# A change to a kernel

A Trainium2 kernel in Tile. Each change is traced through the code before it is run; then its result is given, and at the end why.

## The inputs

From the reference program:

~~~python
D_MODEL = 1024
BATCH = 1
SEQ = 256
DEPTH = 1
HEAD_DIM = 64
HEADS_DIFF = 4
HEADS_MOBA = 8
N_HEADS_TOTAL = HEADS_DIFF + HEADS_MOBA
DIFF_WIDTH = HEADS_DIFF * 2 * HEAD_DIM
MOBA_WIDTH = HEADS_MOBA * HEAD_DIM
MIX_WIDTH = DIFF_WIDTH + MOBA_WIDTH
IN_PROJ_WIDTH = 3 * MIX_WIDTH
DIFF_Q_BLOCK = 128
MOBA_BLOCK = 256
MOBA_TOPK = 3
MOBA_Q_CHUNK = 16
NUM_BUCKETS = 32
MAX_DISTANCE = 2048
N_GROUPS = 4
EXPERTS_PER_GROUP = 8
N_EXPERTS = N_GROUPS * EXPERTS_PER_GROUP
EXPERTS_PER_TOKEN = 2
EXPERT_HIDDEN = 256
DISPATCH_CHUNK = 256
RMS_EPS = 1e-6
NEG_INF = -1e30
kernel_name = 'hybrid_diffattn_moba_hier_moe'
_drawn_inputs = setup_inputs
def setup_inputs(seed: int = 0) -> dict:
    key = jax.random.key(seed)
    ks = jax.random.split(key, 20)
    f32 = jnp.float32
    def nrm(k, shape, scale):
        return jax.random.normal(k, shape, f32) * scale
    def gain(k, shape):
        return 1.0 + 0.05 * jax.random.normal(k, shape, f32)
    return {
        'x': nrm(ks[0], (BATCH, SEQ, D_MODEL), 1.0),
        'norm1_g': gain(ks[1], (DEPTH, D_MODEL)),
        'w_in': nrm(ks[2], (DEPTH, D_MODEL, IN_PROJ_WIDTH), D_MODEL ** -0.5),
        'diff_q_g': gain(ks[3], (DEPTH, HEAD_DIM)),
        'diff_k_g': gain(ks[4], (DEPTH, HEAD_DIM)),
        'lambda_q1': nrm(ks[5], (DEPTH, HEAD_DIM), 0.1),
        'lambda_k1': nrm(ks[6], (DEPTH, HEAD_DIM), 0.1),
        'lambda_q2': nrm(ks[7], (DEPTH, HEAD_DIM), 0.1),
        'lambda_k2': nrm(ks[8], (DEPTH, HEAD_DIM), 0.1),
        'diff_sub_g': gain(ks[9], (DEPTH, 2 * HEAD_DIM)),
        'moba_q_g': gain(ks[10], (DEPTH, HEAD_DIM)),
        'moba_k_g': gain(ks[11], (DEPTH, HEAD_DIM)),
        'rel_bias': nrm(ks[12], (NUM_BUCKETS, N_HEADS_TOTAL), 0.5),
        'w_out': nrm(ks[13], (DEPTH, MIX_WIDTH, D_MODEL), MIX_WIDTH ** -0.5),
        'norm2_g': gain(ks[14], (DEPTH, D_MODEL)),
        'router_group': nrm(ks[15], (DEPTH, D_MODEL, N_GROUPS), D_MODEL ** -0.5),
        'router_expert': nrm(ks[16], (DEPTH, N_GROUPS, D_MODEL, EXPERTS_PER_GROUP), D_MODEL ** -0.5),
        'w_gate': nrm(ks[17], (DEPTH, N_EXPERTS, D_MODEL, EXPERT_HIDDEN), D_MODEL ** -0.5),
        'w_up': nrm(ks[18], (DEPTH, N_EXPERTS, D_MODEL, EXPERT_HIDDEN), D_MODEL ** -0.5),
        'w_down': nrm(ks[19], (DEPTH, N_EXPERTS, EXPERT_HIDDEN, D_MODEL), EXPERT_HIDDEN ** -0.5),
    }
def setup_inputs(seed=0):
    import zlib
    import numpy as np
    out = dict(_drawn_inputs(seed))
    spreads = {}
    factors = {'lambda_q1': 8.0, 'moba_q_g': 3.675, 'moba_k_g': 3.434}
    for name, (base, spread) in spreads.items():
        noise = np.random.default_rng([zlib.crc32(name.encode()), seed]).standard_normal(out[name].shape)
        drawn = base * np.exp(spread * noise) if base else spread * noise
        out[name] = __import__('jax').numpy.asarray(drawn.astype(out[name].dtype))
    for name, factor in factors.items():
        out[name] = (out[name] * factor).astype(out[name].dtype)
    return out
~~~

## The kernel

This version passes the check below. Parts that the changes do not touch are left out, as marked.

~~~python
from contextlib import ExitStack
import numpy as np
import concourse.bass as bass
import concourse.tile as tile
from concourse import mybir
from concourse._compat import with_exitstack
F32 = mybir.dt.float32
F32R = mybir.dt.float32r
BF16 = mybir.dt.bfloat16
I32 = mybir.dt.int32
U32 = mybir.dt.uint32
AF = mybir.ActivationFunctionType
ALU = mybir.AluOpType
AX = mybir.AxisListType
PSUM = bass.MemoryType.PSUM
DRAM = bass.MemoryType.DRAM
P = 128
S = 256
D = 1024
NC = S // P
KC = D // P
HD = 64
E = 32
HID = 256
CAP = 32
EPS = 1e-6
LAMBDA_INIT = 0.8 - 0.6 * float(np.exp(-0.3 * 0))
RING = 16
SPLIT = 4
LATE, LATE2 = 4, 2
SLOTS = RING + LATE + LATE2
CUTS = (0,256,512,768,896,1024)
OVER_E = 28
OVER_AT = 16 + 3 * OVER_E + 2
A_COLS = {}
# ... lines 36 to 40 left out
A_KEPT = A_COLS["lam"][0]
NB = 384
@with_exitstack
def hybrid_layer_kernel(ctx: ExitStack, tc: tile.TileContext, x, w_in, w_out, w_gate, w_up, w_down, smalls, relb, out):
    nc = tc.nc
    ring = ctx.enter_context(tc.tile_pool(name="ring", bufs=RING))
    per = ctx.enter_context(tc.tile_pool(name="per", bufs=1))
    tiny = ctx.enter_context(tc.tile_pool(name="tiny", bufs=4))
    dram = ctx.enter_context(tc.tile_pool(name="dram", bufs=1, space=DRAM))
    sm = per.tile([P, A_KEPT], F32, name="sm")
    x2 = per.tile([P, NC, D], F32, name="x2")
    rstd = per.tile([P, NC], F32, name="rstd")
    neglam = per.tile([P, 1], F32, name="neglam")
    def col(name, i=None):
        a, b = A_COLS[name]
        return sm[:, a:b] if i is None else sm[:, a + i : a + i + 1]
    ident = col("ident")
# ... lines 58 to 62 left out
    zeros = per.tile([P, P], BF16, name="zeros")
    nc.vector.memset(zeros, 0.0)
    def rows4(w, r0, c0):
        return w[r0 : r0 + 512, c0 : c0 + 512].rearrange("(k p) f -> p k f", p=P)
# ... lines 67 to 84 left out
    tiles = []
# ... lines 86 to 90 left out
    def home(j):
        if j >= 16 + SLOTS:
            return home(j - SLOTS)
        if LATE0 <= j < LATE0 + LATE:
            return "late"
        return "late2" if j >= 16 + RING + LATE else "ring"
    def fill(i, limit=len(units)):
        while len(tiles) < limit:
            j = len(tiles)
            h = home(j)
            if h not in pools:
                return
            cap = size[h] - (3 if h == "ring" and OVER_AT - RING <= i < OVER_AT else 0)
            if len(used[h]) >= cap and used[h][len(used[h]) - cap] >= i:
                return
            src, k, parts = units[j]
            t = pools[h].tile([P, 2048], F32, name=f"u{j}", tag=h)
            tv = t.rearrange("p (k f) -> p k f", k=k)
            for q in range(parts):
                if j == 0:
                    ks = slice(q * k // parts, (q + 1) * k // parts)
                    nc.sync.dma_start(tv[:, ks], src[:, ks])
                    if q == 0:
                        nc.sync.dma_start(x2[:, 1, :], x[P:, :])
                elif j < len(units) - 1:
                    nc.sync.dma_start(tv, src)
                else:
                    for a, b in zip(CUTS, CUTS[1:]):
                        nc.sync.dma_start(tv[:, :, a:b], src[:, :, a:b])
            tiles.append(t)
            used[h].append(j)
    def unit(i):
        fill(i, max(i + 1, early["units"]))
        return tiles[i]
    def rms_scale(ss, n, width, out_ap):
        v = tiny.tile([P, width], F32, name="rv", tag="rv")
        nc.vector.tensor_scalar(v, ss, 1.0 / n, EPS, op0=ALU.mult, op1=ALU.add)
        y0 = tiny.tile([P, width], F32, name="ry", tag="ry")
        nc.scalar.activation(y0, v, AF.Ln)
        nc.scalar.activation(y0, y0, AF.Exp, scale=-0.5)
        t = tiny.tile([P, width], F32, name="rt", tag="rt")
        nc.vector.tensor_tensor(t, y0, y0, op=ALU.mult)
        nc.vector.tensor_tensor(t, t, v, op=ALU.mult)
        nc.vector.tensor_scalar(t, t, -0.5, 1.5, op0=ALU.mult, op1=ALU.add)
        nc.vector.tensor_tensor(out_ap, y0, t, op=ALU.mult)
    mix = ExitStack()
    pm = mix.enter_context(tc.tile_pool(name="pm", bufs=1, side="right"))
    ps = ctx.enter_context(tc.tile_pool(name="ps", bufs=2, space=PSUM))
    with ExitStack() as att:
        pd = att.enter_context(tc.tile_pool(name="pd", bufs=1))
        pa = att.enter_context(tc.tile_pool(name="pa", bufs=1))
        pw = att.enter_context(tc.tile_pool(name="pw", bufs=2))
        xhs = [p.tile([P, KC // 2, S], F32R, name="xh") for p in (pd, pm)]
        xls = [p.tile([P, KC // 2, S], F32R, name="xl") for p in (pd, pm)]
        qT = pa.tile([P, 4, S], F32, name="qT")
        kT = pa.tile([P, 4, S], F32, name="kT")
        rb = pw.tile([33, 12 + NB], F32, name="rb", tag="bias", bufs=3)
        rsb = pw.tile([12, NB], F32, name="rsb", tag="bias", bufs=3)
        rdr = dram.tile([12, NB], F32, name="rdr")
        gks = tiny.tile([P, 2], F32, name="gks", tag="gks", bufs=1)
        gsub = tiny.tile([P, 1], F32, name="gsub", tag="gsub", bufs=1)
        state = {}
        def x_transposed(c):
            if c == 1:
                state["xg"] = pa.tile([P, KC, P], F32, name="xg", tag="vt")
            for q4 in range(2):
                pt = ps.tile([P, 512], F32, name="pt", tag="tr")
# ... lines 158 to 160 left out
                xg = pw.tile([P, 4, P], F32, name="xg", tag="qk", bufs=2) if c == 0 else state["xg"][:, q4 * 4 : q4 * 4 + 4, :]
# ... lines 162 to 168 left out
        def x_norm():
            for c in range(NC):
                sq = (qT if c == 0 else kT).rearrange("p h t -> p (h t)")
                ss = tiny.tile([P, 1], F32, name="ss", tag="ss")
                nc.scalar.activation(sq, x2[:, c, :], AF.Square, accum_out=ss)
                rms_scale(ss, D, 1, rstd[:, c : c + 1])
        def scalars():
            lsc = tiny.tile([P, HD], F32, name="lsc", tag="lsc", bufs=1)
            ls = tiny.tile([P, 2], F32, name="ls", tag="ls", bufs=1)
            for i in range(2):
                a = i * 2 * HD
                nc.vector.tensor_tensor(lsc, lam[:, a : a + HD], lam[:, a + HD : a + 2 * HD], op=ALU.mult)
                nc.vector.tensor_reduce(ls[:, i : i + 1], lsc, axis=AX.X, op=ALU.add)
            nc.scalar.activation(ls, ls, AF.Exp)
            nc.vector.scalar_tensor_tensor(neglam, ls[:, 1:2], -LAMBDA_INIT, ls[:, 0:1], op0=ALU.add, op1=ALU.subtract)
            nc.vector.scalar_tensor_tensor(gks, col("gq"), HD**-0.5, col("gk"), op0=ALU.mult, op1=ALU.mult)
            nc.vector.tensor_scalar(gsub, col("sub"), 1.0 - LAMBDA_INIT, None, op0=ALU.mult)
        def bias_table():
            pb = ps.tile([P, 512], F32, name="pb", tag="tr")
            nc.tensor.matmul(pb[:12, :NB], rb[:, :12], rb[:, 12:], start=True, stop=True)
            nc.vector.tensor_copy(rsb, pb[:12, :NB])
            nc.sync.dma_start(rdr, rsb)
        def bias_loads():
            state["bias"] = [bias_tile(h0, nc.sync) for h0 in (0, 2, 4)]
        def bias_tile(h0, eng):
            t = pw.tile([P, 2, 256], F32, name="bias", tag="bias", bufs=3)
            src = bass.AP(tensor=rdr.tensor, offset=rdr.offset + h0 * NB, ap=[[1, P], [NB, 2], [1, 256]])
            eng.dma_start(t, src)
            return t
        def stage(u, k):
            raw = unit(u)[:, k * 512 : (k + 1) * 512]
            hi = pm.tile([P, 512], F32R, name="hi", tag="hi", bufs=SPLIT)
            lo = pm.tile([P, 512], F32R, name="lo", tag="lo", bufs=SPLIT)
            nc.scalar.activation(hi, raw, AF.Copy)
            (nc.gpsimd if u * 4 + k in () else nc.vector).tensor_tensor(lo, raw, hi.bitcast(F32), op=ALU.subtract)
            return hi, lo
        def product_calls(hls, c, k0, first, last, pp, cols=slice(0, 512)):
            pp = pp[:, : cols.stop - cols.start]
            for kk, (hi, lo) in enumerate(hls):
                half, k = divmod(k0 + kk, KC // 2)
                ah = xhs[half][:, k, c * P : (c + 1) * P]
                al = xls[half][:, k, c * P : (c + 1) * P]
                for i, (a, w) in enumerate(((ah, hi), (al, hi), (ah, lo))):
                    yield lambda a=a, w=w, kk=kk, i=i: nc.tensor.matmul(
                        pp, a, w[:, cols], start=first and kk == 0 and i == 0, stop=last and kk == len(hls) - 1 and i == 2)
        def products(*args):
            for call in product_calls(*args):
                state["mm"] = call()
        def new_pp():
            return [ps.tile([P, 512], F32, name="pp", tag="pp") for _ in range(NC)]
        def post_qk(pps, g):
            ss = tiny.tile([P, NC, 8], F32, name="ssq", tag="ssq")
            raws = []
            for c in range(NC):
                raw = pw.tile([P, 8, HD], F32, name="qk", tag="qk", bufs=2)
# ... lines 224 to 228 left out
            for c in range(NC):
                sq = ps.tile([P, 512], F32, name="sq", tag="lg")
                nc.scalar.activation(sq, raws[c].rearrange("p h d -> p (h d)"), AF.Square)
                nc.vector.tensor_reduce(ss[:, c, :], sq.rearrange("p (h d) -> p h d", h=8), axis=AX.X, op=ALU.add)
            r = tiny.tile([P, NC, 8], F32, name="rq", tag="rq")
# ... lines 234 to 237 left out
        def heads_transposed(raws, dst, gscale):
            for c in range(NC):
                pt = ps.tile([P, 512], F32, name="pt", tag="tr")
                flat = raws[c].rearrange("p h d -> p (h d)")
                for j in range(4):
                    nc.tensor.transpose(pt[:, j * P : (j + 1) * P], flat[:, j * P : (j + 1) * P], ident)
                nc.scalar.activation(
                    dst[:, :, c * P : (c + 1) * P], pt.rearrange("p (j t) -> p j t", j=4), AF.Copy,
                    scale=1.0 if gscale is None else gscale)
        def post_v(pps):
            state["vt"] = dst = pa.tile([P, NC, 512], F32, name="vt", tag="vt")
            for c in range(NC):
                nc.scalar.activation(dst[:, c, :], pps[c], AF.Copy, scale=rstd[:, c : c + 1])
        def backward(ap):
            (ps_, pn), (_, n_) = ap.ap
            return bass.AP(tensor=ap.tensor, offset=ap.offset + n_ - 1, ap=[[ps_, pn], [-1, n_]])
        def step_a(g, hp):
            bt = state["bias"][hp // 2 if g == 0 else 2 + hp]
            lgs = [ps.tile([P, 512], F32, name="lg", tag="lg") for _ in range(2)]
            n = pw.tile([P, 2, 384], F32, name="n", tag="n", bufs=2)
            state[("n", g, hp)] = n
            for c in range(NC):
                nk = (c + 1) * P
                cs = slice(c * P, c * P + nk)
                for m in range(2):
                    r = slice(m * HD, (m + 1) * HD)
                    nc.tensor.matmul(lgs[m][:, cs], qT[r, hp, c * P : (c + 1) * P], kT[r, hp, :nk], start=True, stop=True)
            for c in range(NC):
                nk = (c + 1) * P
                cs = slice(c * P, c * P + nk)
                mn = tiny.tile([P, 2], F32, name="mn", tag="mn")
                s = tiny.tile([P, 2], F32, name="s", tag="s")
                for m in range(2):
                    nc.vector.tensor_tensor_reduce(
                        n[:, m, cs], lgs[m][:, cs], backward(bt[:, hp % 2 if g == 0 else m, :nk]), -1.0, 3.0e38,
                        op0=ALU.add, op1=ALU.min, accum_out=mn[:, m : m + 1])
                    nc.scalar.activation(n[:, m, cs], n[:, m, cs], AF.Exp, bias=mn[:, m : m + 1], scale=-1.0,
                                         accum_out=s[:, m : m + 1])
                rr = tiny.tile([P, 2], F32, name="rr", tag="rr")
# ... lines 277 to 280 left out
                else:
                    nc.vector.tensor_copy(state["rinv"][:, c, hp : hp + 1], rr[:, 0:1])
                    f = tiny.tile([P, 1], F32, name="f", tag="f")
                    nc.vector.scalar_tensor_tensor(f, s[:, 0:1], neglam, rr[:, 1:2], op0=ALU.mult, op1=ALU.mult)
                    nc.vector.scalar_tensor_tensor(n[:, 0, cs], n[:, 1, cs], f, n[:, 0, cs], op0=ALU.mult, op1=ALU.add)
        def step_b(g, hp):
            for m in range(1 if g == 0 else 2):
                pt = ps.tile([P, 512], F32, name="pt", tag="tr")
                for i in range(3):
                    nc.tensor.transpose(pt[:, i * P : (i + 1) * P], state[("n", g, hp)][:, m, i * P : (i + 1) * P], ident)
                w = pw.tile([P, 384], F32, name="wT", tag="wT", bufs=4)
                if m == 0:
                    nc.scalar.activation(w, pt[:, :384], AF.Copy)
                else:
                    nc.vector.tensor_copy(w, pt[:, :384])
                state[("wT", g, hp, m)] = w
        def step_c(g, hp):
            if g == 0:
                w, v, av = state[("wT", 0, hp, 0)], state["vt"], state["av"]
                lo = slice(hp * P, (hp + 1) * P)
                nc.tensor.matmul(av[0][:, lo], w[:, 0:P], v[:, 0, lo], start=True, stop=True)
                nc.tensor.matmul(av[1][:, lo], w[:, P : 2 * P], v[:, 0, lo], start=True, stop=False)
                nc.tensor.matmul(av[1][:, lo], w[:, 2 * P : 3 * P], v[:, 1, lo], start=False, stop=True)
                return
            at = ps.tile([P, 512], F32, name="at", tag="av")
            for kc in range(NC):
                for m in range(2):
                    w = state[("wT", 1, hp, m)]
                    f = hp * P + m * HD
                    nc.tensor.matmul(
                        at[m * HD : (m + 1) * HD, kc * P : S], state["vt"][:, kc, f : f + HD], w[:, kc * S : S + kc * P],
                        start=kc == 0, stop=kc == 1, tile_position=(0, m * HD))
            h, l = xhs[1][:, hp, :], xls[1][:, hp, :]
            nc.scalar.activation(h, at[:, :S], AF.Copy)
            nc.vector.tensor_tensor(l, at[:, :S], h.bitcast(F32), op=ALU.subtract)
        def begin():
            state["av"] = [ps.tile([P, 512], F32, name="av", tag="av") for _ in range(NC)]
            state["rinv"] = tiny.tile([P, NC, 4], F32, name="rinv", tag="rinv")
        def finish():
            r = state["rinv"]
            r2 = tiny.tile([P, NC, 4], F32, name="r2", tag="r2")
            ss = tiny.tile([P, NC, 4], F32, name="ssa", tag="ssa")
            yt = pa.tile([P, NC, 512], F32, name="y", tag="vt")
            state["y"] = ys = []
            for c in range(NC):
                y = yt[:, c, :].rearrange("p (h d) -> p h d", h=4)
                nc.vector.tensor_tensor(
                    y, state["av"][c].rearrange("p (h d) -> p h d", h=4),
                    r[:, c, :].unsqueeze(2).broadcast_to([P, 4, P]), op=ALU.mult)
                nc.scalar.activation(state["av"][c], y.rearrange("p h d -> p (h d)"), AF.Square)
                nc.vector.tensor_reduce(ss[:, c, :], state["av"][c].rearrange("p (h d) -> p h d", h=4), axis=AX.X, op=ALU.add)
                ys.append(y)
            rms_scale(ss.rearrange("p c h -> p (c h)"), 2 * HD, NC * 4, r2.rearrange("p c h -> p (c h)"))
            for c in range(NC):
                nc.vector.tensor_tensor(ys[c], ys[c], r2[:, c, :].unsqueeze(2).broadcast_to([P, 4, P]), op=ALU.mult)
        def transposed():
            for c in range(NC):
                flat = state["y"][c].rearrange("p h d -> p (h d)")
                pt = ps.tile([P, 512], F32, name="pt", tag="tr")
                for j in range(4):
                    nc.tensor.transpose(pt[:, j * P : (j + 1) * P], flat[:, j * P : (j + 1) * P], ident)
                pv = pt.rearrange("p (j t) -> p j t", j=4)
                h = xhs[0][:, :, c * P : (c + 1) * P]
                l = xls[0][:, :, c * P : (c + 1) * P]
                nc.scalar.activation(h, pv, AF.Copy, scale=gsub)
                nc.vector.scalar_tensor_tensor(l, pv, gsub, h.bitcast(F32), op0=ALU.mult, op1=ALU.subtract)
        def keep_warm(n):
            t = ps.tile([P, 512], F32, name="warm", tag="av")
            for _ in range(n):
                nc.tensor.matmul(t, zeros, zeros.unsqueeze(1).broadcast_to([P, 4, P]), start=True, stop=True)
        keep_warm(8)
        x_transposed(0)
# ... lines 353 to 357 left out
        lam = pw.tile([P, 2, 384], F32, name="n", tag="n", bufs=2).rearrange("p m t -> p (m t)")[:, : 4 * HD]
        nc.sync.dma_start(lam, smalls[:, A_KEPT : A_KEPT + 4 * HD])
        def all_units():
            early["units"] = len(units)
        def attention(g, hp):
            return lambda: step_a(g, hp), lambda: step_b(g, hp), lambda: step_c(g, hp)
        (a0, b0, c0), (a1, b1, c1), (a2, b2, c2), (a3, b3, c3) = [attention(0, hp) for hp in range(4)]
        (d0, e0, f0), (d1, e1, f1), (d2, e2, f2), (d3, e3, f3) = [attention(1, hp) for hp in range(4)]
        def more_bias():
            state["bias"].append(bias_tile(2 * len(state["bias"]), nc.gpsimd))
        todo = {
            (0, 1): [bias_table], (0, 2): [bias_loads, all_units], (1, 0): [scalars],
            (3, 0): [begin, a0], (3, 1): [a1, more_bias], (3, 2): [b0, a2], (3, 3): [b1, c0, a3],
            (4, 0): [more_bias, b2, c1], (4, 1): [b3, c2], (4, 2): [c3, finish],
            (5, 1): [d0, more_bias], (5, 2): [d1], (5, 3): [e0, d2],
        }
        ahead, pend = [stage(0, i) for i in range(SPLIT - 2)], None
        def staged(i):
            for j in range(2 * i + SPLIT - 2, 2 * i + SPLIT):
                if j < 64:
                    ahead.append(stage(j // 4, j % 4))
            return [ahead.pop(0) for _ in range(2)]
        for ng, what in enumerate("qkvqkv"):
            g = ng // 3
            pps = new_pp()
            for b in range(4):
                hl = staged(ng * 4 + b)
                if ng == 0 and b == 0:
                    products(hl, 0, 0, True, False, pps[0])
                    x_transposed(1)
                    products(hl, 1, 0, True, False, pps[1])
                else:
                    for c in range(NC):
                        products(hl, c, b * 2, b == 0, b == 3, pps[c])
                if ng == 0 and b == 1:
                    x_norm()
                if b == (1 if ng == 5 else 2) and pend is not None:
                    with tc.issue_after(state["mm"].ins):
                        heads_transposed(*pend)
# ... lines 397 to 401 left out
            if what == "v":
                post_v(pps)
            else:
                pend = post_qk(pps, g), qT if what == "q" else kT, gks[:, g : g + 1] if what == "k" else None
        todo = {(0, 0): [e1, d3], (0, 1): [f0, e2], (1, 0): [f1, e3], (1, 1): [f2, f3]}
        for nh in range(2):
# ... lines 408 to 417 left out
    pools["late"] = ctx.enter_context(tc.tile_pool(name="late", bufs=LATE, reuse_waits="tile"))
    rt = ctx.enter_context(tc.tile_pool(name="rt", bufs=1, reuse_waits="tile"))
    ss2 = rt.tile([P, NC, 3], F32, name="ss2")
    ones = rt.tile([P, P], BF16, name="ones")
    nc.gpsimd.memset(ones, 1.0)
    tri = rt.tile([P, P], BF16, name="tri")
    nc.gpsimd.tensor_copy(tri, col("tri"))
    W = rt.tile([P, NC, E], F32, name="W")
    R1 = rt.tile([P, NC, E], F32, name="R1")
    flag = rt.tile([P, 1], I32, name="flag")
    xr = mix.enter_context(tc.tile_pool(name="xr", bufs=1, reuse_waits="tile"))
    rw = col("router").rearrange("p (k e) -> p k e", k=KC)
    nc.gpsimd.tensor_tensor(rw, rw, col("g2").unsqueeze(2).broadcast_to([P, KC, 40]), op=ALU.mult)
    fill(14)
    pls = [ps.tile([P, 512], F32, name="pl", tag="lg") for _ in range(NC)]
    sel = [{} for _ in range(NC)]
    def small(name, w, dt=F32):
        return rt.tile([P, w], dt, name=name, tag=name, bufs=2)
    def added(c, n0, n, pp):
        for h in range(0, n, 256):
            dst = x2[:, c, n0 + h : n0 + h + 256]
            nc.vector.tensor_tensor(dst, dst, pp[:, h : h + 256], op=ALU.add)
    def turned(c, n0, n, m):
        calls, xTs = [], []
        for h in range(n // m):
            pt = ps.tile([P, 512], F32, name="pt", tag="tr")[:, :m]
            src = x2[:, c, n0 + h * m : n0 + (h + 1) * m]
            dst = xr.tile([P, 2, P], F32, name="xT", tag="xT", bufs=4)
            def call(j, src=src, pt=pt, dst=dst, h=h):
                r = nc.tensor.transpose(pt[:, j * P : (j + 1) * P], src[:, j * P : (j + 1) * P], ident)
                if j == m // P - 1:
                    flat = dst.rearrange("p j t -> p (j t)")[:, :m]
                    if h == 0:
                        nc.vector.tensor_copy(flat, pt)
                    else:
                        nc.scalar.activation(flat, pt, AF.Copy)
                return r
            for j in range(m // P):
                calls.append(lambda j=j, call=call: call(j))
                xTs.append((dst, j))
        return calls, xTs
    def routed(c, n0, xTs):
        for j, (xT, i) in enumerate(xTs):
            k = n0 // P + j
            yield lambda k=k, xT=xT, i=i: nc.tensor.matmul(
                pls[c][:, :40], xT[:, i, :], rw[:, k, :], start=k == 0, stop=k == KC - 1)
    def squared(c, n0, n, pp, part):
        nc.scalar.activation(pp[:, :n], x2[:, c, n0 : n0 + n], AF.Square, accum_out=ss2[:, c, part : part + 1])
    def in_order(*calls):
        for call in calls:
            with tc.issue_after(state["mm"].ins):
                state["mm"] = call()
    def select(c):
        pl, d = pls[c], sel[c]
        gm, gi, pen = small("gm", 8), small("gi", 8, U32), small("pen", 4)
        Lm, em, ei = small("Lm", E), small("em", 8), small("ei", 8, U32)
        oh, mb = small("oh", 2 * E, BF16).rearrange("p (i e) -> p i e", i=2), small("mb", E)
        nc.vector.max(gm, pl[:, 32:40])
        nc.vector.max_index(gi, gm, pl[:, 32:40])
        nc.vector.tensor_tensor(pen, gi[:, 0:1].broadcast_to([P, 4]), col("iota")[:, 0:4], op=ALU.not_equal)
        nc.vector.scalar_tensor_tensor(
            Lm.rearrange("p (g e) -> p g e", g=4), pen.unsqueeze(2).broadcast_to([P, 4, 8]), -1.0e30,
            pl[:, 0:32].rearrange("p (g e) -> p g e", g=4), op0=ALU.mult, op1=ALU.add)
        nc.vector.max(em, Lm)
        nc.vector.max_index(ei, em, Lm)
        nc.vector.tensor_tensor(oh, ei[:, 0:2].unsqueeze(2).broadcast_to([P, 2, E]),
                                col("iota").unsqueeze(1).broadcast_to([P, 2, E]), op=ALU.is_equal)
        d["oh"] = oh
        prk = pl[:, 64 : 64 + E]
        for c2 in range(c + 1):
            for i in range(2):
                nc.tensor.matmul(prk, tri if c2 == c else ones, sel[c2]["oh"][:, i, :],
                                 start=c2 == 0 and i == 0, stop=c2 == c and i == 1)
        nc.vector.tensor_tensor(mb, oh[:, 0, :], oh[:, 1, :], op=ALU.add)
        nc.vector.scalar_tensor_tensor(R1[:, c, :], prk, 1.0, mb, op0=ALU.add, op1=ALU.mult)
        d.update(gm=gm, em=em)
    def token_scale(c):
        sst = small("sst", 1)
        nc.vector.tensor_tensor(sst, ss2[:, c, 0:1], ss2[:, c, 1:2], op=ALU.add)
        if c == 1:
            nc.vector.tensor_tensor(sst, sst, ss2[:, c, 2:3], op=ALU.add)
        rms_scale(sst, D, 1, rstd[:, c : c + 1])
    def weights(c):
        r2, d = rstd[:, c : c + 1], sel[c]
        gm, em, oh = d["gm"], d["em"], d["oh"]
        ngm, gs, ge, ee, w1, w2, wa = (small(n, w) for n, w in (
            ("ngm", 2), ("gs", 1), ("ge", 4), ("ee", 1), ("w1", 1), ("w2", 1), ("wa", E)))
        nc.vector.scalar_tensor_tensor(ngm[:, 0:1], gm[:, 0:1], -1.0, r2, op0=ALU.mult, op1=ALU.mult)
# ... lines 506 to 510 left out
        nc.vector.tensor_tensor(w2, w1, ee, op=ALU.mult)
        nc.vector.tensor_scalar(wa, oh[:, 1, :], w2, None, op0=ALU.mult)
        nc.vector.scalar_tensor_tensor(W[:, c, :], oh[:, 0, :], w1, wa, op0=ALU.mult, op1=ALU.add)
    u = 16
    G = 4
    x2p = x2.rearrange("t c (p k) -> t c k p", k=KC)
    g2p = A_COLS["g2p"][0]
    def places(g, c):
        p = rt.tile([P, G, CAP], F32, name="Pm", tag="Pm", bufs=2)
        r = R1[:, c, g * G : (g + 1) * G].unsqueeze(2).broadcast_to([P, G, CAP])
        it = col("iota1").unsqueeze(1).broadcast_to([P, G, CAP])
        nc.vector.tensor_tensor(p, r, it, op=ALU.is_equal)
        ps_ = rt.tile([P, G * CAP], F32, name="Ps", tag="Ps", bufs=2)
        state["ps"] = nc.vector.tensor_scalar(ps_, p.rearrange("p g s -> p (g s)"), rstd[:, c : c + 1], None, op0=ALU.mult)
        return p, ps_
    def gathered(st, q4, pg, a, b):
        state["xe"] = nc.vector.tensor_tensor(
            st["xe"][:, q4 * 4 : q4 * 4 + 4, a:b], pg.rearrange("p (j t) -> p j t", j=4)[:, :, a:b],
            sm[:, g2p + q4 * 4 : g2p + q4 * 4 + 4].unsqueeze(2).broadcast_to([P, 4, b - a]), op=ALU.mult)
    def prep(g):
        st = {"g": g}
        st["P"] = [places(g, c) for c in range(NC)]
        st["xe"] = ew.tile([P, KC, G * CAP], F32, name="xe", tag="xe", bufs=1)
        for q4 in range(2):
            pg = ps.tile([P, 512], F32, name="pg", tag="tr")
            for j in range(4):
                for c in range(NC):
                    nc.tensor.matmul(pg[:, j * P : (j + 1) * P], x2p[:, c, q4 * 4 + j, :], st["P"][c][1],
                                     start=c == 0, stop=c == NC - 1)
            gathered(st, q4, pg, 0, P)
        return st
    def weighted(st):
        g = st["g"]
        pt = ps.tile([P, 512], F32, name="ptr", tag="tr")
        for c in range(NC):
            q = ew.tile([P, G, CAP], F32, name="Pw", tag="Pw", bufs=2)
            nc.vector.tensor_tensor(q, st["P"][c][0],
                                    W[:, c, g * G : (g + 1) * G].unsqueeze(2).broadcast_to([P, G, CAP]), op=ALU.mult)
            nc.tensor.transpose(pt[:, c * P : (c + 1) * P], q.rearrange("p g s -> p (g s)"), ident)
        if g < E // G - 1:
            st["pT"] = ex.tile([P, S], F32, name="pT", tag="pT")
            st["o"] = ex.tile([P, D], F32, name="oG", tag="oG")
        else:
            t = pools["late"].tile([P, 2048], F32, name="oL", tag="late")
            st["o"], st["pT"] = t[:, :D], t[:, D : D + S]
        nc.scalar.activation(st["pT"], pt[:, :S], AF.Copy)
    def hidden(e, st, after=(None, None)):
        j0 = (e % G) * CAP
        pgu = ps.tile([P, 512], F32, name="pgu", tag="pp")
        for half in range(2):
            wv = unit(place[e][half]).rearrange("p (k f) -> p k f", k=KC)
            for k in range(KC):
                for jj in range(2):
                    j = half * 2 + jj
                    nc.tensor.matmul(
                        pgu[j * 32 : (j + 1) * 32, :P], st["xe"][:, k, j0 : j0 + CAP],
                        wv[:, k, jj * P : (jj + 1) * P], start=k == 0, stop=k == KC - 1, tile_position=(0, j * 32))
            if half == 0 and after[0]:
                after[0]()
        gus = ew.tile([P, P], F32, name="gus", tag="gus", bufs=2)
        nc.scalar.activation(gus, pgu[:, :P], AF.Copy)
        pt = ps.tile([P, 512], F32, name="ptr", tag="tr")
        state["tp"] = nc.tensor.transpose(pt[:, :P], gus, ident)
        sg = ew.tile([P, 2 * CAP], F32, name="sg", tag="sg", bufs=2)
        nc.scalar.activation(sg, pt[:, : 2 * CAP], AF.Silu)
        hT = ew.tile([P, 2, CAP], F32, name="hT", tag="hT", bufs=2)
        nc.vector.tensor_tensor(hT.rearrange("p c s -> p (c s)"), sg, pt[:, 2 * CAP : 4 * CAP], op=ALU.mult)
        if after[1]:
            after[1]()
        return hT
    def down(e, st, hT):
        j0 = (e % G) * CAP
        dv = unit(place[e][2]).rearrange("p (c n) -> p c n", c=2)
        pd = ps.tile([P, 512], F32, name="pd", tag="tr")
        for c in range(2):
            for j in range(4):
                nc.tensor.matmul(pd[j * 32 : (j + 1) * 32, :256], hT[:, c, :], dv[:, c, j * 256 : (j + 1) * 256],
                                 start=c == 0, stop=c == 1, tile_position=(0, j * 32))
        for j in range(4):
            dst = st["o"][j0 : j0 + CAP, j * 256 : (j + 1) * 256]
            if j % 2 == 0:
                nc.scalar.activation(dst, pd[j * 32 : (j + 1) * 32, :256], AF.Copy)
            else:
                nc.vector.tensor_copy(dst, pd[j * 32 : (j + 1) * 32, :256])
    y = []
    def combined(st, c, nh):
        nc.tensor.matmul(y[c][nh], st["pT"][:, c * P : (c + 1) * P], st["o"][:, nh * 512 : (nh + 1) * 512],
                         start=st["g"] == 0, stop=st["g"] == E // G - 2)
        if st["g"] == E // G - 2:
            dst = x2[:, c, nh * 512 : (nh + 1) * 512]
            nc.vector.tensor_tensor(dst, dst, y[c][nh], op=ALU.add)
    def combine(st):
        if not y:
            y.extend([ps.tile([P, 512], F32, name="y", tag=t) for t in ("lg", "av")] for _ in range(NC))
        for c in range(NC):
            for nh in range(2):
                combined(st, c, nh)
    def last(e, st, hT):
        j0 = (e % G) * CAP
        dv = unit(place[e][2]).rearrange("p (c n) -> p c n", c=2)
        def first(j):
            pd = ps.tile([P, 512], F32, name="pd", tag="pp")
            a, b = CUTS[j], CUTS[j + 1]
            for c in range(2):
                nc.tensor.matmul(pd[j0 : j0 + CAP, : b - a], hT[:, c, :], dv[:, c, a:b],
                                 start=c == 0, stop=c == 1, tile_position=(0, j0))
            nc.scalar.activation(st["o"][j0 : j0 + CAP, a:b], pd[j0 : j0 + CAP, : b - a], AF.Copy)
        first(0)
        for j in range(len(CUTS) - 1):
            if j < len(CUTS) - 2:
                first(j + 1)
            cs = slice(CUTS[j], CUTS[j + 1])
            w = CUTS[j + 1] - CUTS[j]
            for c in range(NC):
                py = ps.tile([P, 512], F32, name="py", tag="lg" if c == 0 else "av")
                nc.tensor.matmul(py[:, :w], st["pT"][:, c * P : (c + 1) * P], st["o"][:, cs], start=True, stop=True)
                nc.vector.tensor_tensor(x2[:, c, cs], x2[:, c, cs], py[:, :w], op=ALU.add)
            nc.sync.dma_start(out[:, cs].rearrange("(c p) n -> p c n", p=P), x2[:, :, cs])
    def overflow():
        rv = nc.values_load(flag[0:1, 0:1], min_val=0, max_val=S)
        used["ring"] += [OVER_AT - 1] * 3
        with tc.If(rv > CAP):
            tA = ring.tile([P, 2048], F32, name="tA", tag="ring")
            tW = ring.tile([P, 2048], F32, name="tW", tag="ring")
            tH = ring.tile([P, 2048], F32, name="tH", tag="ring")
            xT = tA.rearrange("p (k t) -> p k t", k=KC)
            xn = tW.rearrange("p (c k t) -> p c k t", c=NC, k=KC)
            for c in range(NC):
                nc.scalar.activation(xn[:, c], x2p[:, c], AF.Copy, scale=rstd[:, c : c + 1])
                for q4 in range(2):
                    pt = ps.tile([P, 512], F32, name="ptr", tag="tr")
                    for j in range(4):
                        nc.tensor.transpose(pt[:, j * P : (j + 1) * P], xn[:, c, q4 * 4 + j, :], ident)
                    nc.vector.tensor_tensor(
                        xT[:, q4 * 4 : q4 * 4 + 4, c * P : (c + 1) * P], pt.rearrange("p (j t) -> p j t", j=4),
                        sm[:, g2p + q4 * 4 : g2p + q4 * 4 + 4].unsqueeze(2).broadcast_to([P, 4, P]), op=ALU.mult)
            hv = tH[:, 0:512].rearrange("p (c t) -> p c t", c=2)
            sv = tH[:, 512:1024].rearrange("p (c t) -> p c t", c=2)
            wo = tH[:, 1024 : 1024 + NC * E].rearrange("p (c e) -> p c e", c=NC)
            wc = tH[:, 1152 : 1152 + NC]
            for c in range(NC):
                nc.vector.scalar_tensor_tensor(wo[:, c, :], R1[:, c, :], CAP + 0.5, W[:, c, :], op0=ALU.is_gt, op1=ALU.mult)
            with tc.For_i(0, E, 1) as ie:
                for i, wsrc in enumerate((w_gate, w_up)):
                    nc.sync.dma_start(tW.rearrange("p (k f) -> p k f", k=KC),
                                      wsrc[bass.ds(ie, 1)].rearrange("a (p k) f -> p (a k) f", p=P))
                    wv = tW.rearrange("p (k f) -> p k f", k=KC)
                    for c in range(2):
                        ph = ps.tile([P, 512], F32, name="ph", tag="pp")
                        for k in range(KC):
                            nc.tensor.matmul(ph[:, :S], wv[:, k, c * P : (c + 1) * P], xT[:, k, :], start=k == 0, stop=k == KC - 1)
                        if i == 0:
                            nc.scalar.activation(sv[:, c, :], ph[:, :S], AF.Silu)
                        else:
                            nc.vector.tensor_tensor(hv[:, c, :], sv[:, c, :], ph[:, :S], op=ALU.mult)
                nc.sync.dma_start(tW.rearrange("p (c n) -> p c n", c=2),
                                  w_down[bass.ds(ie, 1)].rearrange("a (c p) n -> p (a c) n", p=P))
                wv = tW.rearrange("p (c n) -> p c n", c=2)
                for c in range(NC):
                    nc.vector.tensor_copy(wc[:, c : c + 1], wo[:, c, bass.ds(ie, 1)])
                    for nh in range(2):
                        py = ps.tile([P, 512], F32, name="py", tag="tr")
                        for kc in range(2):
                            nc.tensor.matmul(py, hv[:, kc, c * P : (c + 1) * P], wv[:, kc, nh * 512 : (nh + 1) * 512],
                                             start=kc == 0, stop=kc == 1)
                        dst = x2[:, c, nh * 512 : (nh + 1) * 512]
                        nc.vector.scalar_tensor_tensor(dst, py, wc[:, c : c + 1], dst, op0=ALU.mult, op1=ALU.add)
    st = {"g": 0, "P": []}
    for nh, c in ((0, 1), (0, 0), (1, 0)):
        if (nh, c) != (0, 0):
            hls = [h for b in range(2) for h in staged(28 + nh * 2 + b)]
        pp = ps.tile([P, 512], F32, name="pp", tag="pp")
        products(hls, c, 4, True, True, pp)
        added(c, nh * 512, 512, pp)
        turn, xTs = turned(c, nh * 512, 512, 256)
        if nh == 0:
            for call in turn:
                call()
            squared(c, 0, 512, pp, 0)
            for call in routed(c, 0, xTs):
                call()
    ppa, ppb = [ps.tile([P, 512], F32, name="pp", tag="av") for _ in range(2)]
    pa_, pb_ = [list(product_calls(hls, 1, 4, True, True, t, slice(n, n + 256))) for n, t in ((0, ppa), (256, ppb))]
    in_order(*pa_[:6], *turn[:2], *pa_[6:9], *turn[2:], *pa_[9:])
    added(1, 512, 256, ppa)
    squared(0, 512, 512, pp, 1)
    r0 = list(routed(0, 512, xTs))
    turna, xTa = turned(1, 512, 256, 128)
    in_order(*pb_[:4], *r0[:2], *pb_[4:7], *r0[2:], *turna, *pb_[7:])
    added(1, 768, 256, ppb)
    turnb, xTb = turned(1, 768, 256, 128)
    in_order(*routed(1, 512, xTa), *turnb)
    squared(1, 512, 256, ppa, 1)
    in_order(*routed(1, 768, xTb))
    squared(1, 768, 256, ppb, 2)
    pgs = [ps.tile([P, 512], F32, name="pg", tag="av") for _ in range(2)]
    zrhs = zeros.unsqueeze(1).broadcast_to([P, 4, P])
    in_order(*[lambda t=t: nc.tensor.matmul(t, zeros, zrhs, start=True, stop=False) for t in pgs],
             *[lambda: nc.tensor.matmul(pgs[0], zeros, zrhs, start=False, stop=False) for _ in range(3)])
    for c in range(NC):
        select(c)
        token_scale(c)
        st["P"].append(places(0, c))
        if c == 1:
            mix.close()
            ew = ctx.enter_context(tc.tile_pool(name="ew", bufs=2, side="right", reuse_waits="tile"))
            pools["late2"] = ctx.enter_context(tc.tile_pool(name="late2", bufs=LATE2, side="right", reuse_waits="tile"))
            ex = ctx.enter_context(tc.tile_pool(name="ex", bufs=1, reuse_waits="tile"))
            fill(u)
            st["xe"] = ew.tile([P, KC, G * CAP], F32, name="xe", tag="xe", bufs=1)
        for k in range(KC):
            nc.tensor.matmul(pgs[k // 4][:, k % 4 * P : k % 4 * P + P], x2p[:, c, k, :], st["P"][c][1],
                             start=False, stop=c == 1 and k % 4 == 3)
    for a, b in ((0, CAP), (CAP, G * CAP)):
        for q4 in range(2):
            gathered(st, q4, pgs[q4], a, b)
    hT = hidden(0, st)
    with tc.issue_after(state["ps"].ins):
        for c in range(NC):
            weights(c)
    pc = pls[1][:, 128 : 128 + E]
    for c in range(NC):
        for i in range(2):
            nc.tensor.matmul(pc, ones, sel[c]["oh"][:, i, :], start=c == 0 and i == 0, stop=c == NC - 1 and i == 1)
    cm = small("cm", 1)
    with tc.issue_after(state["ps"].ins):
        nc.vector.tensor_reduce(cm, pc, axis=AX.X, op=ALU.max)
        nc.vector.tensor_copy(flag, cm)
    with tc.issue_after(state["xe"].ins):
        weighted(st)
    for g in range(E // G):
        final = g == E // G - 1
        for i in range(G - 2 if final else G):
            e = g * G + i
            if e > 0:
                hT = hidden(e, st)
            if i == 0 and g > 0:
                weighted(st)
            if e == OVER_E:
                overflow()
            if i == G - 1:
                nxt = prep(g + 1)
            down(e, st, hT)
        if final:
            rest = [lambda c=c, nh=nh: combined(before, c, nh) for c in range(NC) for nh in range(2)]
            h0 = hidden(E - 2, st, rest[:2])
            h1 = hidden(E - 1, st)
            with tc.issue_after(state["tp"].ins):
                for f in rest[2:]:
                    f()
            down(E - 2, st, h0)
            last(E - 1, st, h1)
        else:
            if g < E // G - 2:
                combine(st)
            before, st = st, nxt
_OUTS = [((1, 256, 1024), "float32")]
def _bucket_onehot():
    i = np.arange(NB)
    dist = i - 127
    n = np.maximum(dist, 0)
    nf = np.maximum(n, 1).astype(np.float64)
    large = 16 + (np.log(nf / 16) / np.log(2048 / 16) * 16 + 1e-9).astype(np.int64)
    b = np.where(n < 16, n, np.minimum(large, 31))
    oh = np.zeros((33, NB), np.float32)
    oh[b, i] = 1.0
    oh[:, dist < 0] = 0.0
    oh[32, dist < 0] = 1.0
    return oh
def _layout(inputs):
    a = {k: np.asarray(v) for k, v in inputs.items()}
    def pk(v):
        return v.reshape(KC, P).T
    def two(v):
        return np.concatenate([v, v])
    def rows(v):
        return np.broadcast_to(v[None, :], (P, v.shape[0]))
    idx = np.arange(P)
    parts = {
        "ident": np.eye(P, dtype=np.float32),
        "g1": pk(a["norm1_g"][0]),
        "gq": np.stack([two(a["diff_q_g"][0]), two(a["moba_q_g"][0])], 1),
# ... lines 793 to 795 left out
        "g2": pk(a["norm2_g"][0]),
        "g2p": a["norm2_g"][0].reshape(P, KC),
        "tri": (idx[:, None] < idx[None, :]).astype(np.float32),
        "iota": rows(np.arange(E, dtype=np.float32)),
        "iota1": rows(np.arange(1, CAP + 1, dtype=np.float32)),
        "router": np.concatenate(
            [a["router_expert"][0].transpose(1, 0, 2).reshape(D, E), a["router_group"][0], a["router_group"][0]], 1
        ).reshape(KC, P, 40).transpose(1, 0, 2).reshape(P, KC * 40),
    }
    smalls = np.concatenate([parts[n] for n in A_COLS], 1).astype(np.float32, copy=False)
    relb = np.concatenate(
        [np.concatenate([a["rel_bias"], np.full((1, 12), -1e30, np.float32)], 0), _bucket_onehot()], 1)
# ... lines 808 to 811 left out
def kernel(**inputs):
    import concourse.bacc as _bacc
    from concourse.bass_utils import run_bass_kernel_spmd as _run
    nc = _bacc.Bacc("TRN2", target_bir_lowering=False, num_devices=1)
    arrays, args = {}, []
    for name, a in _layout(inputs).items():
        a = np.ascontiguousarray(a)
        arrays[f"in_{name}_dram"] = a
        args.append(nc.dram_tensor(f"in_{name}_dram", a.shape, mybir.dt.from_np(a.dtype), kind="ExternalInput").ap())
    outs = []
    for i, (shape, dtype) in enumerate(_OUTS):
        outs.append(nc.dram_tensor(f"out_{i}_dram", shape, mybir.dt.from_np(np.dtype(dtype)), kind="ExternalOutput").ap())
# ... lines 824 to 828 left out
~~~

## The check

Each version is built for the chip and then run in the instruction-level simulator with its race detector on. The run must end, and the outputs must be finite and agree with the reference within bounds. A version can fail by a data race, a semaphore race, a deadlock, NaN or inf, wrong values, a read of memory that it has not written, or a refusal by the build. The simulator fills memory that was never written with NaN and refuses most reads of bytes that still belong to an earlier tile. Tile gives a tile its slot at its first write; tiles of one tag take their slots in the order in which the code first writes them, while other ready work may be reordered; a deadlock over slots is found when the kernel is built.

## Change 1, to the kernel above

~~~diff
--- before.py
+++ after.py
@@ -447,7 +447,7 @@
                 r = nc.tensor.transpose(pt[:, j * P : (j + 1) * P], src[:, j * P : (j + 1) * P], ident)
                 if j == m // P - 1:
                     flat = dst.rearrange("p j t -> p (j t)")[:, :m]
-                    if h == 0:
+                    if h == 1:
                         nc.vector.tensor_copy(flat, pt)
                     else:
                         nc.scalar.activation(flat, pt, AF.Copy)
@@ -484,10 +484,9 @@
                                 col("iota").unsqueeze(1).broadcast_to([P, 2, E]), op=ALU.is_equal)
         d["oh"] = oh
         prk = pl[:, 64 : 64 + E]
-        for c2 in range(c + 1):
-            for i in range(2):
-                nc.tensor.matmul(prk, tri if c2 == c else ones, sel[c2]["oh"][:, i, :],
-                                 start=c2 == 0 and i == 0, stop=c2 == c and i == 1)
+        in_order(*[lambda c2=c2, i=i: nc.tensor.matmul(
+            prk, tri if c2 == c else ones, sel[c2]["oh"][:, i, :], start=c2 == 0 and i == 0, stop=c2 == c and i == 1)
+            for c2 in range(c + 1) for i in range(2)])
         nc.vector.tensor_tensor(mb, oh[:, 0, :], oh[:, 1, :], op=ALU.add)
         nc.vector.scalar_tensor_tensor(R1[:, c, :], prk, 1.0, mb, op0=ALU.add, op1=ALU.mult)
         d.update(gm=gm, em=em)
@@ -556,25 +555,29 @@
         nc.scalar.activation(st["pT"], pt[:, :S], AF.Copy)
     def hidden(e, st, after=(None, None)):
         j0 = (e % G) * CAP
-        pgu = ps.tile([P, 512], F32, name="pgu", tag="pp")
+        pgu = [ps.tile([P, 512], F32, name="pgu", tag="pp") for _ in range(2)]
+        sg = ew.tile([P, HD], F32, name="sg", tag="sg", bufs=2)
         for half in range(2):
             wv = unit(place[e][half]).rearrange("p (k f) -> p k f", k=KC)
             for k in range(KC):
-                for jj in range(2):
-                    j = half * 2 + jj
+                for j in range(4):
                     nc.tensor.matmul(
-                        pgu[j * 32 : (j + 1) * 32, :P], st["xe"][:, k, j0 : j0 + CAP],
-                        wv[:, k, jj * P : (jj + 1) * P], start=k == 0, stop=k == KC - 1, tile_position=(0, j * 32))
-            if half == 0 and after[0]:
-                after[0]()
-        gus = ew.tile([P, P], F32, name="gus", tag="gus", bufs=2)
-        nc.scalar.activation(gus, pgu[:, :P], AF.Copy)
+                        pgu[half][j * 32 : (j + 1) * 32, :HD], st["xe"][:, k, j0 : j0 + CAP],
+                        wv[:, k, j * HD : (j + 1) * HD], start=k == 0, stop=k == KC - 1, tile_position=(0, j * 32))
+            if half == 0:
+                nc.scalar.activation(sg, pgu[0][:, :HD], AF.Silu)
+                if after[0]:
+                    after[0]()
+        h = ew.tile([P, HD], F32, name="h", tag="h", bufs=2)
+        nc.vector.tensor_tensor(h, sg, pgu[1][:, :HD], op=ALU.mult)
         pt = ps.tile([P, 512], F32, name="ptr", tag="tr")
-        state["tp"] = nc.tensor.transpose(pt[:, :P], gus, ident)
-        sg = ew.tile([P, 2 * CAP], F32, name="sg", tag="sg", bufs=2)
-        nc.scalar.activation(sg, pt[:, : 2 * CAP], AF.Silu)
+        for j in range(4):
+            r = slice(j * 32, (j + 1) * 32)
+            m = j % 2 * HD
+            state["tp"] = nc.tensor.matmul(pt[m : m + HD, j // 2 * CAP : j // 2 * CAP + CAP], h[r], ident[r, r],
+                                           start=True, stop=True, tile_position=(j * 32, m))
         hT = ew.tile([P, 2, CAP], F32, name="hT", tag="hT", bufs=2)
-        nc.vector.tensor_tensor(hT.rearrange("p c s -> p (c s)"), sg, pt[:, 2 * CAP : 4 * CAP], op=ALU.mult)
+        nc.scalar.activation(hT.rearrange("p c s -> p (c s)"), pt[:, : 2 * CAP], AF.Copy)
         if after[1]:
             after[1]()
         return hT
@@ -689,26 +692,26 @@
             squared(c, 0, 512, pp, 0)
             for call in routed(c, 0, xTs):
                 call()
-    ppa, ppb = [ps.tile([P, 512], F32, name="pp", tag="av") for _ in range(2)]
+    ppa, ppb, *pgs = [ps.tile([P, 512], F32, name="pp", tag=t) for t in ("pp", "av", "av", "pp")]
     pa_, pb_ = [list(product_calls(hls, 1, 4, True, True, t, slice(n, n + 256))) for n, t in ((0, ppa), (256, ppb))]
     in_order(*pa_[:6], *turn[:2], *pa_[6:9], *turn[2:], *pa_[9:])
     added(1, 512, 256, ppa)
     squared(0, 512, 512, pp, 1)
     r0 = list(routed(0, 512, xTs))
-    turna, xTa = turned(1, 512, 256, 128)
+    turna, xTa = turned(1, 512, 256, 256)
     in_order(*pb_[:4], *r0[:2], *pb_[4:7], *r0[2:], *turna, *pb_[7:])
     added(1, 768, 256, ppb)
-    turnb, xTb = turned(1, 768, 256, 128)
-    in_order(*routed(1, 512, xTa), *turnb)
+    turnb, xTb = turned(1, 768, 256, 256)
+    zrhs = zeros.unsqueeze(1).broadcast_to([P, 4, P])
+    opened = [lambda t=t: nc.tensor.matmul(t, zeros, zrhs, start=True, stop=False) for t in pgs]
+    in_order(opened[0], *routed(1, 512, xTa), *turnb, opened[1])
     squared(1, 512, 256, ppa, 1)
+    select(0)
     in_order(*routed(1, 768, xTb))
     squared(1, 768, 256, ppb, 2)
-    pgs = [ps.tile([P, 512], F32, name="pg", tag="av") for _ in range(2)]
-    zrhs = zeros.unsqueeze(1).broadcast_to([P, 4, P])
-    in_order(*[lambda t=t: nc.tensor.matmul(t, zeros, zrhs, start=True, stop=False) for t in pgs],
-             *[lambda: nc.tensor.matmul(pgs[0], zeros, zrhs, start=False, stop=False) for _ in range(3)])
     for c in range(NC):
-        select(c)
+        if c == 1:
+            select(1)
         token_scale(c)
         st["P"].append(places(0, c))
         if c == 1:
@@ -718,9 +721,14 @@
             ex = ctx.enter_context(tc.tile_pool(name="ex", bufs=1, reuse_waits="tile"))
             fill(u)
             st["xe"] = ew.tile([P, KC, G * CAP], F32, name="xe", tag="xe", bufs=1)
-        for k in range(KC):
-            nc.tensor.matmul(pgs[k // 4][:, k % 4 * P : k % 4 * P + P], x2p[:, c, k, :], st["P"][c][1],
-                             start=False, stop=c == 1 and k % 4 == 3)
+        calls = [lambda k=k, c=c: nc.tensor.matmul(
+            pgs[k // 4][:, k % 4 * P : k % 4 * P + P], x2p[:, c, k, :], st["P"][c][1],
+            start=False, stop=c == 1 and k % 4 == 3) for k in range(KC)]
+        if c == 0:
+            in_order(*calls[:4])
+            held = calls[4:]
+        else:
+            in_order(*held, *calls)
     for a, b in ((0, CAP), (CAP, G * CAP)):
         for q4 in range(2):
             gathered(st, q4, pgs[q4], a, b)
~~~

### Trace

1. Hunks in order.
- `turned`: VectorE now evacuates `h == 1`, ScalarE the rest; `pt` ("tr"), `xT`.
- `select`: the `prk` matmuls go through `in_order`; `pls[c][:, 64:96]`.
- `hidden`: two `pgu` tiles on "pp"; four 64-column matmuls per k; new `sg`, `h` [128,64]; four matmuls into one `pt` at `tile_position=(j * 32, m)`; Copy into `hT`.
- Tail: `ppa`/`pgs[1]` on "pp", `ppb`/`pgs[0]` on "av"; `turned(..., 256, 256)`; `opened` and `select(0)` move earlier; three zero matmuls are removed.
- Gather matmuls: four of c=0 are issued at once, four are `held` until c=1.

2. `turned`. With n=512, m=256, h=0 goes to ScalarE and h=1 to VectorE, each on its own `pt`. With n=m=256 there is one h, two calls, and `flat = ...[:, :256]` fills the whole [P,2,P] tile. `xTs` is (dst,0),(dst,1), so `routed(1, 512, ·)` gives k=4,5 and `routed(1, 768, ·)` gives k=6,7, with `stop=k == KC - 1` on k=7. The number of xT tiles falls from 10 to 8 against `bufs=4`. Indices match the old ones.

3. "pp" slots, 2 banks. The loop makes pp1, pp2, pp3. `ppa` is first written by `pa_[0]` and takes pp2's slot, whose last user is `squared(0, 0, 512, pp, 0)`, traced earlier. `pgs[1]` is first written by `opened[1]`. It needs pp3 (last user `squared(0, 512, 512, pp, 1)`, traced before) to be released. That activation needs only `added` on pp3, so no cycle forms. `ppa` ends at `squared(1, 512, 256, ppa, 1)`. Then `hidden(0)`: `pgu[0]` takes `ppa`'s slot, and `pgu[1]` waits for `gathered(st, 1, pgs[1], CAP, G*CAP)`. That call depends on gather matmuls traced before `hidden`, not on `pgu`, so the wait resolves.

4. "av" slots. `ppb` and `pgs[0]` are live together in 2 slots; the earlier `at` tiles ended in attention. `y` on "av" comes in `combine`, after `gathered` has released `pgs[0]`. The count fits.

5. Written-bits. `opened[t]` writes all 512 columns on 128 partitions with `start=True`, so every later `start=False` gather matmul adds: c=0's onto zeros, c=1's onto c=0's result. `opened[0]` precedes `calls[:4]` and `opened[1]` precedes `held` in the `in_order` chain. The three removed matmuls added zero, and no reader waited on them alone. For `select(0)`: `pls[0]` finished at `r0` (k=7), and `prk`'s `start` clears bits only in `pls[0]`'s bank, while `pls[1]` accumulates in the other "lg" bank. `select(1)` reads `sel[0]["oh"]`, which `select(0)` wrote. No group loses its bits.

6. `held`. The lambdas bind `k=k, c=c`, and `st["P"][0][1]` stays live on tag "Ps" with `bufs=2` beside c=1's tile. PE order: `calls[:4]`, `prk` of c=1, `held` (k=4..7 into `pgs[1]`), then c=1's calls with stop at k=3 and k=7. Each column block receives both chunks.

7. `hidden`, values. `pgu[half][j*32+s, d]` is hidden unit j*64+d of slot s; the four groups sit in four different quadrants, and each starts with `start=k == 0`. `h = sg * pgu[1][:, :HD]` has one PSUM input and reads only written columns. The matmul gives `h[r].T @ ident[r, r]`, of shape [64,32]:
- j=0: `pt[0:64, 0:32]`, tile (0,0), hidden 0..63.
- j=1: `pt[64:128, 0:32]`, tile (32,64), hidden 64..127.
- j=2: `pt[0:64, 32:64]`, tile (64,0), hidden 128..191.
- j=3: `pt[64:128, 32:64]`, tile (96,64), hidden 192..255.
So `hT[p, c, s]` is hidden c*128+p, which `down` expects from `dv[:, c, ...]`. The arithmetic is right.

8. Operand legality. `h[r]` and `ident[r, r]` both start at partition j*32, matching the row position. The output starts at partition m, 0 or 64, matching the column position. The Trainium skill, "TensorE: Matmul & The Clock Gate", requires these matches at 0/32/64/96, and they hold. All operands are fp32, and no GpSimd or DMA operand touches PSUM. The new tile `h` adds 512 B per partition, and `gus` (1 KiB) is gone.

9. Neighbours on TensorE. Do the four matmuls of step 7 conflict in PSUM? All four write `pt = ps.tile([P, 512], F32, name="ptr", tag="tr")`, which is one bank. j=0 is row tile 0 and j=2 is row tile 64; both write partitions 0..63, quadrants 0 and 1 of that bank. j=1 (row 32) and j=3 (row 96) both write quadrants 2 and 3. The Trainium skill, "PSUM — Partial Sum Buffer", states that different row tiles may not access one bank at once, that software must synchronise them, and that such writes into one bank and quadrant raised the collision error at four or more fp32 columns. Here each matmul writes 32 columns.

10. Does anything order them? The column ranges 0:32 and 32:64 are disjoint, so there is no data dependency between j=0 and j=2. They are traced back to back in `for j in range(4)`, all gated only by the one VectorE write of `h`. Tile gives two TensorE instructions queue order only. Matmuls start and end in program order, but row tiles overlap in time, starting a few nanoseconds apart. `state["tp"]` only serves a later `issue_after`, a NoSync edge. No line separates the pairs, and this happens at the first `hidden(0, st)` and at every expert after it.

11. Contrast with the other tiled matmuls. `pgu`, `pd` and `at` use `tile_position=(0, ...)`: column tiles of row tile 0 on disjoint quadrants, which may share a bank. The old `nc.tensor.transpose(pt[:, :P], gus, ident)` was a single full-array instruction. The row-tiled group is the only new conflict.

12. Remaining places. With `after`, `rest[0]` runs between the halves and writes `y` on "lg"/"av", independent of "pp". For E-2 and E-1, `pgu[0]` is released after Silu and `pgu[1]` after the product, so the next expert's pair only waits. `pd` in `last` uses "pp" after those releases, and `ph` in `overflow` after the same releases of expert 28. `sg`, `h` and `hT` each have `bufs=2`, and h0 and h1 are the two live `hT` tiles. Parts of `weights` are left out; its printed lines read `gm`, `em`, `oh` from `small`, which has `bufs=2`.

13. Weighing. Slots, written-bits and values close. The one fault found is the unsynchronised writes from row tiles 0/64 and 32/96 into the same bank and quadrants of `pt`, present on every schedule from expert 0. A refusal of this pattern at build time is possible, but no printed line shows one. The forecast is a PSUM bank conflict, reported as a data race.

Verdict before the run: it fails with a data race (chance of passing: 14 in 100).

### Result

The version failed with a data race.

~~~text
PsumBankConflict: PSUM bank conflict (core 0): PE WRITE(ptr_1760) and the earlier PE WRITE(ptr_1760) both use PSUM bank 3, partitions 0-31, and nothing orders them: the earlier instruction is PE instruction #711 and engine PE is only synchronized with PE instructions through #693. PSUM collision: two Tensor Engine matmuls from different row tiles (stationary operands at SBUF partitions 0 and 64, tiling mode 32x64) write the same PSUM bank quadrant (partitions 0-63 and 0-63) without ordering. The PE array runs different row tiles of one tiling mode concurrently; on trn2 this is NRT error 1004 (PSUM_COLLISION) at 4 or more fp32 columns per matmul and silently wrong sums at 1-2 columns.
Prior Instruction I-1761 :  PE Matmult wait:S[DVE_49]>=313 out=[dt.float32@ptr_1760_set:[[512, 64], [1, 32]]] in=[dt.float32@sm_66_set:[[669, 32], [1, 32]], dt.float32@h_1758_set:[[64, 32], [1, 64]]] start_tensor_calc=True stop_tensor_calc=True tile_size=(32, 64) tile_position=(0, 0) 
Current Instruction I-1763 :  PE Matmult out=[dt.float32@ptr_1760_set+32:[[512, 64], [1, 32]]] in=[dt.float32@sm_66_set+42880:[[669, 32], [1, 32]], dt.float32@h_1758_set+4096:[[64, 32], [1, 64]]] start_tensor_calc=True stop_tensor_calc=True tile_size=(32, 64) tile_position=(64, 0) 
~~~

## Trying a fix

Steps 9 and 10 found it: PE instruction #711 is I-1761, j=0 at tile_position=(0, 0); I-1763 is j=2 at (64, 0). Both write partitions 0-63 of `ptr_1760`, bank 3. A repair needs every write there on one row tile.

~~~diff
--- before.py
+++ after.py
@@ -572,9 +572,8 @@
         nc.vector.tensor_tensor(h, sg, pgu[1][:, :HD], op=ALU.mult)
         pt = ps.tile([P, 512], F32, name="ptr", tag="tr")
-        for j in range(4):
-            r = slice(j * 32, (j + 1) * 32)
-            m = j % 2 * HD
-            state["tp"] = nc.tensor.matmul(pt[m : m + HD, j // 2 * CAP : j // 2 * CAP + CAP], h[r], ident[r, r],
-                                           start=True, stop=True, tile_position=(j * 32, m))
+        picks = ident.rearrange("p (c m s) -> p m c s", c=2, m=2)
+        for m in range(2):
+            state["tp"] = nc.tensor.matmul(pt[m * HD : (m + 1) * HD, : 2 * CAP], h, picks[:, m],
+                                           start=True, stop=True, tile_position=(0, m * HD))
         hT = ew.tile([P, 2, CAP], F32, name="hT", tag="hT", bufs=2)
         nc.scalar.activation(hT.rearrange("p c s -> p (c s)"), pt[:, : 2 * CAP], AF.Copy)
~~~

Both matmuls now contract all 128 partitions at row position 0 and write separate quadrant pairs, as `at` does. Column (c, s) picks row (2c+m)*32+s of `h`, hence hidden unit c*128+m*64+d, the layout that `hT` had. Slots and bytes stay as they were. The new risks are the build's handling of the strided identity view and a second fault in the rearranged tail; both look small, since broadcast 3-D operands already feed flat outputs. Chance of passing: 85 in 100.

The patched version passed the check.

The run confirms that, with this loop changed, the whole program passes in the simulator; the patched version was not run on a chip. The patch cures the fault and gives up the four 32-row tiles for two full-height matmuls. "A repair needs every write there on one row tile" is too strong: a separate bank for each row tile would also do, and so would a semaphore wait between the conflicting writes. The other hunks were not tested alone. No other printed place shows the slip.

## Why change 1 failed

The rule is in the message and in the Trainium skill, "PSUM — Partial Sum Buffer": different row tiles of one tiling mode run concurrently and must not write one bank and quadrant unsynchronised; disjoint columns do not help. At 32 fp32 columns a chip would be harmed too, with error 1004 (not run). Before the change one full-array `nc.tensor.transpose` did this work, so no second row tile wrote the bank.

The trace in hindsight. Steps 9 and 10 decided it, and both hold. Step 13's doubt is settled: the build accepted the pattern and the simulator reported the conflict. The patched version differs from the failing one only in this loop and passes, so in the simulator the conclusions of steps 3 to 6 on slots, written-bits and `held` held. The message names only the pair j=0 and j=2; the pair j=1 and j=3 has the same form and was not reported. Step 4's "the earlier `at` tiles ended in attention" and step 12's remark on `weights` rested partly on left-out lines.

To carry over. When a change adds matmuls on row tiles, through operands that start at a nonzero partition, list each one's row tile, PSUM bank and output quadrants. Two different row tiles of one tiling mode that write one bank and quadrant with no wait between them can collide even on disjoint columns, since Tile gives them queue order only.
